# A change to a kernel

A Trainium2 kernel in raw Bass. Each change is traced through the code before it is run; then its result is given, and at the end why.

## The inputs

From the reference program:

~~~python
D_MODEL = 1024
BATCH = 1
SEQ = 512
DEPTH = 2
GRID_W = 64
CTX_LEN = 256
BLOCK_Q = 128
CHUNK = 128
ROPE_BASE = 10000.0
EPS = 1e-6
A_HEADS = 6
A_KV_HEADS = 2
A_GROUP = A_HEADS // A_KV_HEADS
A_HEAD_DIM = 64
A_WIDTH = A_HEADS * A_HEAD_DIM
B_GROUPS = 4
B_GROUP_DIM = 64
B_WIDTH = B_GROUPS * B_GROUP_DIM
C_HEADS = 4
C_QK_DIM = 48
C_V_DIM = 2 * C_QK_DIM
C_WIDTH = C_HEADS * C_V_DIM
MIX_WIDTH = A_WIDTH + B_WIDTH + C_WIDTH
IN_SIZES = (A_WIDTH, A_KV_HEADS * A_HEAD_DIM, A_KV_HEADS * A_HEAD_DIM,
            B_WIDTH, B_WIDTH,
            2 * C_HEADS * C_QK_DIM, 2 * C_HEADS * C_QK_DIM, C_WIDTH)
IN_WIDTH = 2304
D_FF = 2816
N_MOD = 9
kernel_name = "hymba_style_gqa_gmlp_diffattn_macaron_dit"
_drawn_inputs = setup_inputs
def setup_inputs(seed: int = 0) -> dict:
    key = jax.random.key(seed)
    ks = jax.random.split(key, 24)
    f32 = jnp.float32
    nrm = lambda k, shape, s: jax.random.normal(k, shape, f32) * s
    gain = lambda k, shape: 1.0 + 0.05 * jax.random.normal(k, shape, f32)
    return {
        "x": nrm(ks[0], (BATCH, SEQ, D_MODEL), 1.0),
        "c": nrm(ks[1], (BATCH, D_MODEL), 1.0),
        "ctx": nrm(ks[2], (BATCH, CTX_LEN, D_MODEL), 1.0),
        "c_ctx": nrm(ks[3], (D_MODEL,), 1.0),
        "w_mod": nrm(ks[4], (DEPTH, D_MODEL, N_MOD * D_MODEL), 0.5 * D_MODEL ** -0.5),
        "b_mod": nrm(ks[5], (DEPTH, N_MOD * D_MODEL), 0.02),
        "g_ffn1": gain(ks[6], (DEPTH, D_MODEL)),
        "w_ffn1_in": nrm(ks[7], (DEPTH, D_MODEL, 2 * D_FF), D_MODEL ** -0.5),
        "w_ffn1_out": nrm(ks[8], (DEPTH, D_FF, D_MODEL), D_FF ** -0.5),
        "g_mix": gain(ks[9], (DEPTH, D_MODEL)),
        "w_mix_in": nrm(ks[10], (DEPTH, D_MODEL, IN_WIDTH), D_MODEL ** -0.5),
        "w_mix_out": nrm(ks[11], (DEPTH, MIX_WIDTH, D_MODEL), MIX_WIDTH ** -0.5),
        "g_qnorm": gain(ks[12], (DEPTH, A_HEAD_DIM)),
        "g_knorm": gain(ks[13], (DEPTH, A_HEAD_DIM)),
        "g_vnorm": gain(ks[14], (DEPTH, B_WIDTH)),
        "w_spatial": nrm(ks[15], (DEPTH, B_GROUPS, CHUNK, CHUNK), CHUNK ** -0.5),
        "b_spatial": gain(ks[16], (DEPTH, B_GROUPS, CHUNK)),
        "lambda_vecs": nrm(ks[17], (DEPTH, 4, C_QK_DIM), 0.1),
        "g_subln": gain(ks[18], (DEPTH, C_V_DIM)),
        "g_ffn2": gain(ks[19], (DEPTH, D_MODEL)),
        "w_ffn2_in": nrm(ks[20], (DEPTH, D_MODEL, 2 * D_FF), D_MODEL ** -0.5),
        "w_ffn2_out": nrm(ks[21], (DEPTH, D_FF, D_MODEL), D_FF ** -0.5),
        "g_final": gain(ks[22], (D_MODEL,)),
    }
def setup_inputs(seed=0):
    import zlib
    import numpy as np
    out = dict(_drawn_inputs(seed))
    spreads = {}
    factors = {'g_ffn1': 5.155,
     'g_mix': 3.651,
     'g_qnorm': 8.0,
     'g_knorm': 8.0,
     'g_vnorm': 7.899,
     'b_spatial': 7.575,
     'g_subln': 21.244,
     'g_ffn2': 5.705}
    for name, (base, spread) in spreads.items():
        noise = np.random.default_rng([zlib.crc32(name.encode()), seed]).standard_normal(out[name].shape)
        drawn = base * np.exp(spread * noise) if base else spread * noise
        out[name] = __import__('jax').numpy.asarray(drawn.astype(out[name].dtype))
    for name, factor in factors.items():
        out[name] = (out[name] * factor).astype(out[name].dtype)
    return out
~~~

## The kernel

This version passes the check below. Parts that the changes do not touch are left out, as marked.

~~~python
from contextlib import ExitStack
import math
import numpy as np
import concourse.bass as bass
from concourse import mybir
F32 = mybir.dt.float32
F32R = mybir.dt.float32r
ALU = mybir.AluOpType
ACT = mybir.ActivationFunctionType
AX = mybir.AxisListType
ds = bass.ds
P = 128
D = 1024
KD = D // P
NLAT, NCTX = 512, 256
T = NLAT + NCTX
TT = T // P
TLAT = NLAT // P
DEPTH = 2
# ... lines 20 to 24 left out
HA, KVA, DA = 6, 2, 64
HC, DC, DV = 4, 48, 96
SLOT = 2048
IN_W = 2304
COLS = {"qa": 0, "ka": 384, "va": 512, "u": 640, "v": 896, "qc": 1152, "kc": 1536, "vc": 1920}
MIX_UNITS = ("v", "u", "va_vc", "vc", "qa", "qa_ka", "c0", "c1", "c2")
MIX_PIECES = {
# ... lines 32 to 36 left out
NMU = len(MIX_UNITS)
SC_A = DA ** -0.5
SC_C = DC ** -0.5
FFN_UNITS = sum(GROUPS) + 4 * len(GROUPS)
def mix_tiles(unit, last):
    return TLAT if last and unit in ("v", "u", "qa", "c0") else TT
# ... lines 43 to 49 left out
    last = l == DEPTH - 1
# ... lines 51 to 68 left out
        self.units, self.groups = [], []
# ... lines 70 to 75 left out
        self.n, self.ng, self.na = len(self.units), len(self.groups), HA * 2 * len(groups)
        self.nga = HA * len(groups)
# ... lines 78 to 87 left out
        for job in self.first_preps:
# ... lines 89 to 95 left out
    def job(self, i):
        return i if i < self.na else 2 * i - self.na
# ... lines 98 to 102 left out
        nk, k0 = self.keys(i)
# ... lines 104 to 121 left out
    last = l == DEPTH - 1
# ... lines 123 to 131 left out
        att = Attention(last)
# ... lines 133 to 138 left out
PHASES = plan_phases()
AT = []
# ... lines 141 to 148 left out
    units, tiles = 1, 0
    for kind, l, which in PHASES:
# ... lines 151 to 170 left out
    col, end = 256 * unit, 256 * unit + 256
# ... lines 172 to 182 left out
def build(nc, A, out):
    with ExitStack() as ctx:
        base = (nc.sbuf_base + 31) // 32 * 32
        top = nc.sbuf_usable_end
        def at(name, shape, dt, offset):
            n = 4
            for s in shape[1:]:
                n *= s
            assert base + offset + n <= top, (name, offset + n, top - base)
            return nc.alloc_sbuf_tensor_at(name, shape, dt, offset=base + offset)
        o = 0
        X = at("X", [P, KD, T], F32, o); o += 4 * KD * T
        XN_AT = o; o += 8 * KD * T
        R_AT = o; o += 16 * SLOT
        ST_AT = o; o += 8 * SLOT
        M_AT = o
        XN = at("XN", [P, 2, KD, T], F32R, XN_AT)
        XLOAD = at("XLOAD", [P, TT, D], F32, XN_AT)
        R = at("R", [P, 2, 2, SLOT], F32R, R_AT)
        ST = at("ST", [P, 2, SLOT], F32, ST_AT)
# ... lines 203 to 213 left out
        QA = at("QA", [P, TT, 512], F32, M_AT)
        QC = at("QC", [P, TT, 16, 64], F32, M_AT + 12288)
# ... lines 216 to 230 left out
        K1 = at("K1", [P, 2, T], F32R, R_AT + 24576)
        Q0 = at("Q0", [P, 2, T], F32R, M_AT + 73728)
# ... lines 233 to 238 stand in the diff
        OUTB = at("OUTB", [P, 4, D], F32, XN_AT)
        OJ = at("OJ", [P, 2, D], F32, XN_AT + 16384)
        GF = at("GF", [P, D], F32, XN_AT + 24576)
        o = M_AT + 73728 + 8 * T
        def const(name, shape, dt=F32):
            nonlocal o
            t = at(name, shape, dt, o)
            n = 4
            for s in shape[1:]:
                n *= s
            o += (n + 31) // 32 * 32
# ... lines 250 to 255 stand in the diff
        SCV = const("SCV", [P, KD, 2])
        MODS = const("MODS", [P, 18 * KD, 2])
        AA = const("AA", [P, KD, 2])
        GG = const("GG", [P, KD, 2])
        ROPA = const("ROPA", [P, 2, TLAT, DA])
        ROPC = const("ROPC", [P, 2, TLAT, DC])
        GQK = const("GQK", [P, 2, DA])
        GV = const("GV", [P, 256])
        GS = const("GS", [P, 1])
        RST = const("RST", [P, 8])
        MSQ = const("MSQ", [P, 8])
        MSS = const("MSS", [P, 8])
        SM = const("SM", [P, 64])
# ... lines 269 to 273 left out
        VSS = const("VSS", [P, 8])
# ... lines 275 to 279 left out
        FSS = const("FSS", [P, TLAT])
        FMS = const("FMS", [P, TLAT])
        FRS = const("FRS", [P, TLAT])
        PS = ctx.enter_context(nc.psum_tensor("PS", [P, 8, 512], F32))
        PF = PS[:, :, :].rearrange("p b n -> p (b n)")
        sems = {}
        def sem(name):
            s = ctx.enter_context(nc.semaphore(name))
            sems[name] = s
            return s
        w_landed = [sem("w_landed0"), sem("w_landed1")]
        w_hi, w_split, unit_done, evacuated = sem("w_hi"), sem("w_split"), sem("unit_done"), sem("evacuated")
        mw_landed = [sem("mw_landed0"), sem("mw_landed1")]
        ms_landed = [sem(f"ms_landed{i}") for i in range(3)]
        mr_done, mr_t = sem("mr_done"), sem("mr_t")
        ms_used, mac_done, acc_clear, fin_mm, mod_ready = (sem("ms_used"), sem("mac_done"), sem("acc_clear"),
# ... lines 296 to 302 stand in the diff
                                                          sem("xn_hi"), sem("xn_lo"), sem("ab_done"))
        cst, vrow_in, vec_t, vec_ev, scv_done = (sem("cst"), sem("vrow_in"), sem("vec_t"), sem("vec_ev"),
                                                 sem("scv_done"))
        x_in, xt_mm, xt_ev, rope_in, layer_in = (sem("x_in"), sem("xt_mm"), sem("xt_ev"), sem("rope_in"),
                                                 sem("layer_in"))
        mix_mm, mix_act, mix_lo = sem("mix_mm"), sem("mix_act"), sem("mix_lo")
        ws_t, ws_hi, ws_lo = sem("ws_t"), sem("ws_hi"), sem("ws_lo")
        v_sq, v_ms, v_rstd, v_n, v_hi, v_lo = (sem("v_sq"), sem("v_ms"), sem("v_rstd"), sem("v_n"), sem("v_hi"),
                                               sem("v_lo"))
# ... lines 312 to 316 left out
        s_mm, mx_done, ex_done, p_done, t_mm, t_hi, t_lo = (sem("s_mm"), sem("mx_done"), sem("ex_done"),
                                                            sem("p_done"), sem("t_mm"), sem("t_hi"), sem("t_lo"))
        pv_mm, y_hi, y_lo = sem("pv_mm"), sem("y_hi"), sem("y_lo")
# ... lines 320 to 333 left out
        BC = PF[:, 3072:3072 + T]
# ... lines 335 to 356 left out
            part, h, tiles, _ = att.groups[g]
            return part, h, slice(tiles[0] * P, (tiles[-1] + 1) * P), 6 + g % 2 if part == "A" else 6
# ... lines 359 to 364 stand in the diff
        def parts(p, l, which):
            u, e, h, m, n = AT[p].get("units", 0), AT[p].get("evac", 0), 0, 0, 0
            out_ = []
            slots = module_slots(l, which)
            for g, size in enumerate(GROUPS):
# ... lines 370 to 374 left out
        def count(p, key):
            return AT[p].get(key, 0)
# ... lines 377 to 383 left out
        def next_is_prefetched(p, u):
            nxt = u + 1
            if nxt >= TOTAL["units"]:
                return False
            return not any(ph[0] == "out" and AT[i]["units"] == nxt for i, ph in enumerate(PHASES))
# ... lines 389 to 394 left out
        def _(sp):
# ... lines 396 to 425 left out
            for p, (kind, l, which) in enumerate(PHASES):
# ... lines 427 to 468 left out
                if kind == "mix":
                    u0 = count(p, "units")
                    for w, name in enumerate(MIX_UNITS):
                        u = u0 + w
                        slot_free(u)
                        if len(MIX_PIECES[name]) == 1:
                            c0, n = MIX_PIECES[name][0]
# ... lines 476 to 482 left out
                        if w == 1:
                            products_done(sp, u0 - 1)
                            sp.dma_start(GQK[:, 0, :], A["g_qnorm"][l].partition_broadcast(P)).then_inc(layer_in, 16)
                            sp.dma_start(GQK[:, 1, :], A["g_knorm"][l].partition_broadcast(P)).then_inc(layer_in, 16)
                            sp.dma_start(GV[:, :], A["g_vnorm"][l].partition_broadcast(P)).then_inc(layer_in, 16)
                            sp.dma_start(WSR[:, :, :], A["w_spatial"][l].rearrange("g p q -> p g q")) \
                                .then_inc(layer_in, 16)
# ... lines 490 to 500 stand in the diff
                            sp.dma_start(dst[b * 64:(b + 1) * 64, 0:3, :], src).then_inc(w_landed[u % 2], 16)
                        src = w_mo[l, 384:640, cols].rearrange("(j r) c -> r j c", r=P)
                        sp.dma_start(dst[:, 3:5, :], src).then_inc(w_landed[u % 2], 16)
                        src = w_mo[l, 640:1024, cols].rearrange("(j r) c -> r j c", r=DV)
                        sp.dma_start(dst[0:DV, 5:9, :], src).then_inc(w_landed[u % 2], 16)
            products_done(sp, TOTAL["units"] - 1)
            sp.dma_start(GF[:, :], A["g_final"].partition_broadcast(P)).then_inc(gf_in, 16)
            for t in range(TLAT):
                sp.wait_ge(f_n, t + 1)
# ... lines 510 to 512 left out
        def _(pool):
# ... lines 514 to 520 left out
            for p, (kind, l, which) in enumerate(PHASES):
                if kind == "norm":
# ... lines 523 to 540 left out
                    nt = tok // P
                    pool.tensor_tensor(RST[:, 0:nt], MSQ[:, 0:nt], NEGH[:, 0:nt], ALU.pow).then_inc(rstd_done, 1)
                if kind == "mix":
                    last = l == DEPTH - 1
# ... lines 545 to 562 left out
        def dve_mix(dve, p, l, last, link, split_lo):
            u0, n0, lo0 = count(p, "units"), count(p, "mix_mm"), count(p, "mix_lo")
            ntq = TLAT if last else TT
            tok = NLAT if last else T
            n = lo = 0
            for w, name in enumerate(MIX_UNITS):
                if w + 1 < NMU:
                    split_lo(u0 + w + 1)
# ... lines 571 to 576 stand in the diff
                    dve.tensor_tensor(WST[:, 1, :, :], PS[:, 6, :].rearrange("p (g q) -> p g q", g=4),
                                      WST[:, 0, :, :].bitcast(F32), ALU.subtract).then_inc(ws_lo, 1)
                if name == "u":
                    dve.wait_ge(v_sq, count(p, "v_tiles") + ntq)
                    dve.tensor_scalar(VMS[:, 0:ntq], VSS[:, 0:ntq], 1.0 / 256, EPS, ALU.mult, ALU.add) \
# ... lines 582 to 654 left out
            sb, tb, hb, gb, cb = (count(p, k) for k in ("score", "tile", "half", "group", "yc"))
            def prep_lo(job):
                dst = prep_dst(job)
                for n, t0, m in prep_tiles(att, job):
                    dve.wait_ge(t_hi, hb + n + 1)
                    tok_ = slice(t0 * P, (t0 + m) * P)
                    for b in range(2):
                        rows = slice(64 * b, 64 * b + 64)
                        src = half_bank(n, m)[rows]
# ... lines 664 to 667 left out
                        else:
                            for half in ((rows,) if job[0] == "C" else (slice(0, 64), slice(64, 128))):
                                ins = dve.tensor_tensor(dst[b][half, 1, tok_], src,
                                                        dst[b][rows, 0, tok_].bitcast(F32), ALU.subtract)
# ... lines 672 to 682 stand in the diff
                dve.wait_ge(ex_done, sb + att.job(i) + nc_)
                link(dve.reciprocal(SM[:, 8 + j:8 + j + nc_], SM[:, 4 + j:4 + j + nc_]))
                if nc_ == 1:
                    dve.tensor_scalar(PB[:, pb, 0:nk], PB[:, pb, 0:nk], SM[:, 8 + j:9 + j], None, ALU.mult) \
                        .then_inc(p_done, 1)
                else:
                    link(dve.tensor_scalar(PB[:, 3, 0:nk], PB[:, 3, 0:nk], SM[:, 9 + j:10 + j], LM[:, 5:6],
                                           ALU.mult, ALU.mult))
                    dve.scalar_tensor_tensor(PB[:, pb, 0:nk], PB[:, pb, 0:nk], SM[:, 8 + j:9 + j],
                                             PB[:, 3, 0:nk], ALU.mult, ALU.subtract).then_inc(p_done, 1)
            for job in att.first_preps:
                prep_lo(job)
# ... lines 695 to 701 stand in the diff
                    part, h, toks, bank = y_places(att, g)
                    rows = slice(64 * (h // 3), 64 * (h // 3) + 64)
                    dve.wait_ge(y_hi, gb + g + 1)
                    dve.tensor_tensor(Y[rows, 1, h % 3, toks], PS[rows, bank, 0:2 * P],
                                      Y[rows, 0, h % 3, toks].bitcast(F32), ALU.subtract).then_inc(y_lo, 1)
                g = att.ends(i, 4)
                if g is not None and g >= att.nga:
                    dve.wait_ge(yst_mm, cb + g - att.nga + 1)
# ... lines 710 to 718 left out
                if g is not None and g >= att.nga:
                    part, h, toks, bank = y_places(att, g)
                    dve.wait_ge(y_hi, gb + g + 1)
                    dve.tensor_tensor(Y[0:DV, 1, 3 + h, toks], YSQ[0:DV, g % 2, :],
                                      Y[0:DV, 0, 3 + h, toks].bitcast(F32), ALU.subtract).then_inc(y_lo, 1)
                if 0 <= i < att.n:
                    g = att.units[i][2]
                    q0 = (att.units[i][3] % 2) * P
                    for n, a, m in att.parts(i):
                        dve.wait_ge(t_hi, hb + n + 1)
                        dve.tensor_tensor(PT[:, g % 2, 1, a:a + m, q0:q0 + P],
                                          half_bank(n, m).rearrange("p (k q) -> p k q", q=P),
# ... lines 731 to 739 stand in the diff
            b = ROT[:, 1, 0:heads * d].rearrange("p (h d) -> p h d", d=d)
            dve.tensor_tensor(a, x, cos.unsqueeze(1).broadcast_to([P, heads, d]), ALU.mult)
# ... lines 742 to 749 left out
        def pe_mix(pe, p, l, last, passes):
            u0, n0, lo0 = count(p, "units"), count(p, "mix_mm"), count(p, "mix_lo")
# ... lines 752 to 811 left out
            sb, tb, hb, gb, cb = (count(p, k) for k in ("score", "tile", "half", "group", "yc"))
# ... lines 813 to 827 left out
            def scores(i):
                part, h, g, t = att.units[i]
                nk, k0 = att.keys(i)
                if i == 0 or att.units[i - 1][:2] != (part, h):
                    pe.wait_ge(t_lo, hb + att.needs(i))
                for c in range(att.comps(i)):
                    b, n = att.score_buf(i, c), att.job(i) + c
                    if n >= 2:
                        pe.wait_ge(ex_done, sb + n - 1)
                    if part == "A":
                        q, k = prep_dst(("A", "q", h // 2))[h % 2], (K0, K1)[h // 3]
                    else:
                        q, k = c_q(h)[c], c_k(h)[c]
                    q = q[:, t * P:(t + 1) * P]
                    second = h % 2 if part == "A" else c
                    hi = slice(64 * second, 64 * second + 64)
                    for j0 in range(0, nk, 512):
                        jn = min(512, nk - j0)
                        dst = PF[:, b * 1024 + j0:b * 1024 + j0 + jn]
                        pe.matmul(dst, q[hi], k[hi, 1, k0 + j0:k0 + j0 + jn], start=True, stop=False)
                        ins = pe.matmul(dst, q, k[:, 0, k0 + j0:k0 + j0 + jn], start=False, stop=True)
                    ins.then_inc(s_mm, 1)
            def transposes(i, b):
                pe.wait_ge(p_done, tb + i + 1)
                nk, k0 = att.keys(i)
# ... lines 853 to 859 left out
            def values(g):
                part, h, tiles, final = att.groups[g]
                nk, k0 = att.keys(final)
# ... lines 863 to 868 left out
                rows = P if part == "A" else DV
# ... lines 870 to 879 left out
            for i in att.steps:
                if att.na <= i + 3 < att.n:
                    scores(i + 3)
                g, early = att.ends(i, 1), ("C", "q", 1) in att.preps.get(i, [])
                if g is not None and early:
# ... lines 885 to 894 stand in the diff
                    values(g)
                g = att.ends(i, 3)
                if g is not None and g >= att.nga:
                    pe.wait_ge(yr_done, cb + g - att.nga + 1)
                    if g == att.nga:
                        pe.wait_ge(y_lo, gb + g)
                    else:
                        pe.wait_ge(yn_done, cb + g - att.nga)
# ... lines 903 to 915 left out
        def _(act):
            def split_hi(u, it=None):
# ... lines 918 to 925 stand in the diff
                ins = act.activation(SCV[:, :, i], VEC[:, i * KD:(i + 1) * KD], ACT.Silu)
            ins.then_inc(scv_done, 1)
            for p, (kind, l, which) in enumerate(PHASES):
                last = l == DEPTH - 1
                if kind == "norm":
# ... lines 931 to 944 left out
                    for k in range(KD):
# ... lines 946 to 948 left out
                        ins = act.activation(NY[:, k % 2, 0:NLAT], NT[:, k % 2, 0:NLAT], ACT.Identity,
                                             scale=AA[:, k, 0:1], bias=MODS[:, shift + k, 0:1])
                        if both:
                            ins = act.activation(NY[:, k % 2, NLAT:T], NT[:, k % 2, NLAT:T], ACT.Identity,
                                                 scale=AA[:, k, 1:2], bias=MODS[:, shift + k, 1:2])
# ... lines 954 to 975 left out
                if kind == "mix":
                    u0, n0 = count(p, "units"), count(p, "mix_mm")
                    n = 0
                    for w, name in enumerate(MIX_UNITS):
                        if w + 1 < NMU:
                            split_hi(u0 + w + 1)
                        if name == "va_vc":
                            act.wait_ge(v_n, l + 1)
                            nt = TLAT if last else TT
                            act.activation(VN[:, 0, 0:nt, :], VF[:, 0:nt, :], ACT.Copy).then_inc(v_hi, 1)
                        for t in range(mix_tiles(name, last)):
# ... lines 987 to 992 left out
                            elif name == "va_vc":
                                act.activation(VA[:, 0, t, :], b[:, 0:128], ACT.Copy)
                                act.activation(VC[:, 0, t, 0:128], b[:, 128:256], ACT.Copy).then_inc(mix_act, 1)
                            elif name == "vc":
                                act.activation(VC[:, 0, t, 128:384], b, ACT.Copy).then_inc(mix_act, 1)
                            elif name == "qa":
                                act.activation(QA[:, t, 0:256], b, ACT.Copy).then_inc(mix_act, 1)
                            elif name == "qa_ka":
                                act.activation(QA[:, t, 256:512], b, ACT.Copy).then_inc(mix_act, 1)
                            else:
# ... lines 1003 to 1009 stand in the diff
                                act.activation(VJ[:, t, :], VF[:, t, :], ACT.Square,
                                               accum_out=VSS[:, t:t + 1]).then_inc(v_sq, 1)
                            n += 1
                        if name == "v":
                            act.wait_ge(ws_t, l + 1)
                            act.activation(WST[:, 0, :, :], PS[:, 6, :].rearrange("p (g q) -> p g q", g=4),
                                           ACT.Copy).then_inc(ws_hi, 1)
# ... lines 1017 to 1024 left out
                    sb, tb, hb, gb, cb = (count(p, k) for k in ("score", "tile", "half", "group", "yc"))
                    def prep_hi(job):
                        dst = prep_dst(job)
                        for n, t0, m in prep_tiles(att, job):
                            act.wait_ge(t_mm, hb + n + 1)
                            tok_ = slice(t0 * P, (t0 + m) * P)
                            for b in range(2):
                                rows = slice(64 * b, 64 * b + 64)
                                src = half_bank(n, m)[rows]
# ... lines 1034 to 1039 left out
                    def exps(i, c):
                        nk, k0 = att.keys(i)
                        b, pb, j = att.score_buf(i, c), att.prob_buf(i, c), att.col(i, c)
                        act.wait_ge(mx_done, sb + att.job(i) + c + 1)
# ... lines 1044 to 1051 stand in the diff
                        if 0 <= i + 2 < att.n:
                            exps(i + 2, 0)
                        g = att.ends(i, 3)
                        if g is not None:
                            part, h, toks, bank = y_places(att, g)
                            act.wait_ge(pv_mm, gb + g + 1)
                            if part == "A":
                                rows = slice(64 * (h // 3), 64 * (h // 3) + 64)
# ... lines 1060 to 1067 left out
                        if 0 <= i < att.n:
# ... lines 1069 to 1072 left out
                            for n, a, m in att.parts(i):
                                act.wait_ge(t_mm, hb + n + 1)
                                act.activation(PT[:, g % 2, 0, a:a + m, q0:q0 + P],
                                               half_bank(n, m).rearrange("p (k q) -> p k q", q=P),
                                               ACT.Copy).then_inc(t_hi, 1)
                        if att.na <= i + 2 < att.n:
# ... lines 1079 to 1084 stand in the diff
                            act.wait_ge(yn_done, cb + g - att.nga + 1)
                            act.activation(Y[0:DV, 0, 3 + h, toks], YSQ[0:DV, g % 2, :], ACT.Copy) \
# ... lines 1087 to 1094 stand in the diff
                act.wait_ge(f_t, t + 1)
                if t >= 2:
                    act.wait_ge(f_sq, t - 1)
                act.activation(OJ[:, t % 2, :], PF[:, 1024 * (t % 2):1024 * (t % 2) + D], ACT.Square,
                               accum_out=FSS[:, t:t + 1]).then_inc(f_sq, 1)
        @block.vector
        def _(dve):
            steps = [0]
            def link(ins):
                steps[0] += 1
                ins.then_inc(dve_step, 1)
# ... lines 1106 to 1114 stand in the diff
                dve.wait_ge(mac_done, piece + 1 if it is None else piece + 1 + 2 * it)
                for v in range(2):
                    col = SCV[:, k, v:v + 1] if it is None else SCV[:, ds(2 * it + k, 1), v:v + 1]
                    ins = dve.scalar_tensor_tensor(ACC[:, v, :], MW[:, slot, :], col, ACC[:, v, :], ALU.mult, ALU.add)
# ... lines 1119 to 1122 left out
            def finish_module(q, n, place=FN):
                dve.wait_ge(fin_mm, n + 1)
                dve.tensor_tensor(MODS[:, q * KD:(q + 1) * KD, :], place.rearrange("p (k v) -> p k v", v=2),
# ... lines 1126 to 1131 stand in the diff
            dve.tensor_copy(BM[:, 72:144], PS[:, 1, 128:200]).then_inc(vec_ev, 1)
            dve.wait_ge(vec_ev, 1)
            for k in range(KD):
                dve.wait_ge(xt_mm, k + 1)
                b = 2048 if k % 2 else 1024
                dve.tensor_copy(X[:, k, :], PF[:, b:b + T]).then_inc(xt_ev, 1)
# ... lines 1138 to 1147 left out
            for p, (kind, l, which) in enumerate(PHASES):
                last = l == DEPTH - 1
                if kind == "norm":
                    both = has_ctx("norm", l, which)
                    tok = T if both else NLAT
                    nt = tok // P
                    sc = (NMOD * l + 3 * which + 1) * KD
                    gcol = 16 + 16 * which + KD * l
                    dve.scalar_tensor_tensor(AA[:, :, :], MODS[:, sc:sc + KD, :], 1.0,
                                             VEC[:, gcol:gcol + KD].unsqueeze(2).broadcast_to([P, KD, 2]),
                                             ALU.add, ALU.mult).then_inc(ab_done, 1)
                    dve.wait_ge(st_mm, count(p, "stat") + 1)
# ... lines 1160 to 1165 stand in the diff
                            dve.wait_ge(ny_done, count(p, "ny") + k - 1)
                        dve.tensor_tensor(NT[:, k % 2, 0:tok], X[:, k, 0:tok], BC[:, 0:tok], ALU.mult) \
                            .then_inc(nt_done, 1)
# ... lines 1169 to 1180 left out
                if kind == "ffn":
# ... lines 1182 to 1185 left out
                    for g, part, u0, e0, h0, n, q in parts(p, l, which):
# ... lines 1187 to 1219 left out
                        for i in range(n):
# ... lines 1221 to 1228 left out
                            for b, lat, cx in ((0, a_lat, a_ctx), (1, b_lat, b_ctx)):
# ... lines 1230 to 1232 left out
                                if both:
                                    ins = dve.scalar_tensor_tensor(X[:, m, NLAT:T], cx, GG[:, m, 1:2],
                                                                   X[:, m, NLAT:T], ALU.mult, ALU.add)
                            ins.then_inc(evacuated, 1)
                if kind == "mix":
# ... lines 1238 to 1248 stand in the diff
                        ins = dve.scalar_tensor_tensor(X[:, m, 0:NLAT], a_lat, MODS[:, gate + m, 0:1],
                                                       X[:, m, 0:NLAT], ALU.mult, ALU.add)
                        if not last:
                            ins = dve.scalar_tensor_tensor(X[:, m, NLAT:T], a_ctx, MODS[:, gate + m, 1:2],
# ... lines 1253 to 1255 left out
            dve.tensor_scalar(FMS[:, :], FSS[:, :], 1.0 / D, EPS, ALU.mult, ALU.add).then_inc(f_ms, 1)
# ... lines 1257 to 1263 left out
        def _(pe):
# ... lines 1265 to 1330 left out
            for p, (kind, l, which) in enumerate(PHASES):
                last = l == DEPTH - 1
                if kind == "norm":
                    nt = (T if has_ctx("norm", l, which) else NLAT) // P
                    pe.wait_ge(mod_ready, count(p, "fin") + (norm_module(p) is None))
                    for a in range(3):
                        if a == 0:
                            pe.wait_ge(ss_done, count(p, "ss") + KD - 2)
                        else:
                            pe.wait_ge(sqa_done, count(p, "sqa") + a)
                        for t in range(nt):
# ... lines 1342 to 1351 stand in the diff
                if kind == "ffn":
                    both = has_ctx("ffn", l, which)
                    xl0 = AT[p]["xl"]
# ... lines 1355 to 1383 left out
                if kind == "out":
                    u0, e0 = count(p, "units"), count(p, "evac")
                    def y_part(hl, k, s):
                        if k < 3:
                            return Y[:, hl, k, stream(s)]
# ... lines 1389 to 1399 stand in the diff
                    if r or t >= 2:
                        if 4 * r + t - 2 < TLAT:
# ... lines 1402 to 1424 left out
def kernel(**inputs):
# ... lines 1426 to 1430 left out
    A = {name: nc.dram_tensor(name, a.shape, mybir.dt.from_np(a.dtype), kind="ExternalInput").ap()
# ... lines 1432 to 1435 left out
~~~

## The check

Each version is built for the chip and then run in the instruction-level simulator with its race detector on. The run must end, and the outputs must be finite and agree with the reference within bounds. A version can fail by a data race, a semaphore race, a deadlock, NaN or inf, wrong values, a read of memory that it has not written, or a refusal by the build. The simulator fills memory that was never written with NaN and refuses most reads of bytes that still belong to an earlier tile.

## Change 1, to the kernel above

~~~diff
--- before.py
+++ after.py
@@ -233,6 +233,8 @@
         Q1 = at("Q1", [P, 2, T], F32R, M_AT + 36864)
         QB = at("QB", [P, 2, 2, T], F32R, XN_AT + 3 * 4 * T)
         K23 = at("K23", [P, 2, 2, T], F32R, M_AT)
+        OST = at("OST", [P, 2, 9 * P], F32, M_AT)
+        OR = at("OR", [P, 2, 2, 9 * P], F32R, M_AT + 12288)
         PB = at("PB", [P, 4, T], F32, ST_AT)
         YRAW = at("YRAW", [P, 2, 2 * P], F32, ST_AT + 12288)
         YSQ = at("YSQ", [P, 2, 2 * P], F32, ST_AT + 14336)
@@ -250,6 +252,8 @@
             return t
         IDENT = const("IDENT", [P, P])
         ONE = const("ONE", [P, 1])
+        IDR = const("IDR", [P, P], F32R)
+        RSR = const("RSR", [P, 2, 8], F32R)
         NEGH = const("NEGH", [P, 48])
         VEC = const("VEC", [P, 80])
         BM = const("BM", [P, 18 * KD])
@@ -296,7 +300,7 @@
                                                            sem("fin_mm"), sem("mod_ready"))
         gate_ready = sem("gate_ready")
         silu_done, h_hi, h_lo = sem("silu_done"), sem("h_hi"), sem("h_lo")
-        sqa_done = sem("sqa_done")
+        sqa_done, rs_split = sem("sqa_done"), sem("rs_split")
         sq_done, ss_done, st_mm, ms_done, rstd_done = (sem("sq_done"), sem("ss_done"), sem("st_mm"),
                                                        sem("ms_done"), sem("rstd_done"))
         bc_mm, nt_done, ny_done, xn_hi, xn_lo, ab_done = (sem("bc_mm"), sem("nt_done"), sem("ny_done"),
@@ -359,6 +363,9 @@
         def prep_tiles(att, job):
             nt = TT if job[1] == "k" or att.ng > 20 else TLAT
             return [(att.half[job] + b, b * (nt // 2), nt // 2) for b in range(2)]
+        def stage_ring(u):
+            out_phase = any(ph[0] == "out" and 0 <= u - AT[i]["units"] < KD for i, ph in enumerate(PHASES))
+            return (OST, OR) if out_phase else (ST, R)
         def products_done(eng, u, it=None):
             name, value = UNIT_DONE[u] if u >= 0 else ("unit_done", u + 2)
             eng.wait_ge(sems[name], value if it is None else value + 2 * it)
@@ -490,11 +497,13 @@
                             sp.dma_start(LV[:, :, :], A["lambda_vecs"][l].partition_broadcast(P)).then_inc(layer_in, 16)
                 if kind == "out":
                     u0 = count(p, "units")
-                    sp.wait_ge(y_lo, count(p, "group"))
+                    att = Attention(l == DEPTH - 1)
+                    third = max(i for i, x in enumerate(att.units) if x[:2] == ("C", 2))
+                    sp.wait_ge(s_mm, count(p - 1, "score") + att.job(third) + 2)
                     for m in range(KD):
                         u = u0 + m
                         slot_free(u)
-                        dst = ST[:, u % 2, 0:9 * P].rearrange("p (k c) -> p k c", c=P)
+                        dst = OST[:, u % 2, :].rearrange("p (k c) -> p k c", c=P)
                         cols = slice(m * P, (m + 1) * P)
                         for b in range(2):
                             src = w_mo[l, b * 192:(b + 1) * 192, cols].rearrange("(j r) c -> r j c", r=DA)
@@ -571,6 +580,7 @@
                 tiles = mix_tiles(name, last)
                 if name == "v":
                     dve.wait_ge(layer_in, 80 * (l + 1))
+                    link(dve.tensor_scalar(GQK[:, 0, :], GQK[:, 0, :], SC_A, None, ALU.mult))
                     link(dve.tensor_tensor(LVP[:, :, :], LV[:, 0:4:2, :], LV[:, 1:4:2, :], ALU.mult))
                     dve.tensor_reduce(LM[:, 0:2], LVP[:, :, :], AX.X, ALU.add).then_inc(lam_v, 1)
                     dve.wait_ge(ws_hi, l + 1)
@@ -672,11 +682,10 @@
                     ins.then_inc(t_lo, 1)
             def maxima(i, c):
                 nk, k0 = att.keys(i)
-                scale = SC_A if i < att.na else SC_C
                 b, j = att.score_buf(i, c), att.col(i, c)
                 dve.wait_ge(s_mm, sb + att.job(i) + c + 1)
-                link(dve.tensor_reduce(SM[:, 12 + j:13 + j], PF[:, b * 1024:b * 1024 + nk], AX.X, ALU.max))
-                dve.tensor_scalar(SM[:, j:j + 1], SM[:, 12 + j:13 + j], -scale, None, ALU.mult).then_inc(mx_done, 1)
+                dve.tensor_reduce(SM[:, j:j + 1], PF[:, b * 1024:b * 1024 + nk], AX.X, ALU.max, negate=True) \
+                    .then_inc(mx_done, 1)
             def weights(i):
                 nk, k0 = att.keys(i)
                 nc_, pb, j = att.comps(i), att.prob_buf(i, 0), att.col(i, 0)
@@ -695,7 +704,7 @@
             for i in att.steps:
                 if 0 <= i + 1 < att.n:
                     weights(i + 1)
-                if 0 <= i + 3 < att.n:
+                if 0 <= i + 3 < att.na:
                     maxima(i + 3, 0)
                 g = att.ends(i, 4)
                 if g is not None and g < att.nga:
@@ -731,9 +740,12 @@
                                           PT[:, g % 2, 0, a:a + m, q0:q0 + P].bitcast(F32), ALU.subtract) \
                             .then_inc(t_lo, 1)
                 if att.na <= i + 3 < att.n:
+                    maxima(i + 3, 0)
                     maxima(i + 3, 1)
                 for job in att.preps.get(i, []):
                     prep_lo(job)
+                if i in (att.n - 1, att.n):
+                    split_lo(u0 + NMU + i - (att.n - 1))
         def rotate(dve, link, x, cos, sin, heads, d):
             m = d // 4
             a = ROT[:, 0, 0:heads * d].rearrange("p (h d) -> p h d", d=d)
@@ -885,10 +897,10 @@
                     values(g)
                 for job in att.preps.get(i, []):
                     prep(job)
+                if i + 4 < att.na:
+                    scores(i + 4)
                 if 0 <= i + 1 < att.n:
                     transposes(i + 1, 0)
-                if i + 4 < att.na:
-                    scores(i + 4)
                 if 0 <= i + 1 < att.n:
                     transposes(i + 1, 1)
                 if g is not None and not early:
@@ -918,8 +930,9 @@
                 act.wait_ge(w_landed[u % 2], LANDED[u] if it is None else LANDED[u] + 32 * it)
                 if u >= 2 or it is not None:
                     products_done(act, u - 2, it)
+                src, dst = stage_ring(u)
                 for r, a, b in UNIT_WORDS[u]:
-                    ins = act.activation(R[0:r, 0, u % 2, a:b], ST[0:r, u % 2, a:b], ACT.Copy)
+                    ins = act.activation(dst[0:r, 0, u % 2, a:b], src[0:r, u % 2, a:b], ACT.Copy)
                 ins.then_inc(w_hi, 1)
             act.wait_ge(vec_ev, 1)
             for i in range(2):
@@ -1003,7 +1016,8 @@
                                 for c0, h0, hn, j0, jn in c_pieces(int(name[1])):
                                     ins = act.activation(
                                         QC[:, t, h0:h0 + 2 * hn - 1:2, j0:j0 + jn],
-                                        b[:, c0:c0 + hn * jn].rearrange("p (h j) -> p h j", j=jn), ACT.Copy)
+                                        b[:, c0:c0 + hn * jn].rearrange("p (h j) -> p h j", j=jn), ACT.Copy,
+                                        scale=SC_C if h0 < 8 else 1.0)
                                 ins.then_inc(mix_act, 1)
                             if name == "v":
                                 act.wait_ge(mix_act, n0 + n + 1)
@@ -1044,8 +1058,7 @@
                         if c and i > att.na:
                             act.wait_ge(p_done, tb + i)
                         act.activation(PB[:, pb, 0:nk], PF[:, b * 1024:b * 1024 + nk], ACT.Exp,
-                                       scale=SC_A if i < att.na else SC_C, bias=SM[:, j:j + 1],
-                                       accum_out=SM[:, 4 + j:5 + j]).then_inc(ex_done, 1)
+                                       bias=SM[:, j:j + 1], accum_out=SM[:, 4 + j:5 + j]).then_inc(ex_done, 1)
                     for job in att.first_preps:
                         prep_hi(job)
                     for i in att.steps:
@@ -1079,6 +1092,8 @@
                             exps(i + 2, 1)
                         for job in att.preps.get(i, []):
                             prep_hi(job)
+                        if i in (att.n - 1, att.n):
+                            split_hi(u0 + NMU + i - (att.n - 1))
                         g = att.ends(i, 5)
                         if g is not None and g >= att.nga:
                             part, h, toks, bank = y_places(att, g)
@@ -1087,8 +1102,7 @@
                                 .then_inc(y_hi, 1)
                 if kind == "out":
                     u0 = count(p, "units")
-                    split_hi(u0)
-                    for m in range(KD):
+                    for m in range(1, KD):
                         if next_is_prefetched(p, u0 + m):
                             split_hi(u0 + m + 1)
             for t in range(TLAT):
@@ -1106,9 +1120,10 @@
                 dve.wait_ge(dve_step, steps[0])
             def split_lo(u, it=None):
                 dve.wait_ge(w_hi, u + 1 if it is None else u + 1 + 2 * it)
+                src, dst = stage_ring(u)
                 for r, a, b in UNIT_WORDS[u]:
-                    ins = dve.tensor_tensor(R[0:r, 1, u % 2, a:b], ST[0:r, u % 2, a:b],
-                                            R[0:r, 0, u % 2, a:b].bitcast(F32), ALU.subtract)
+                    ins = dve.tensor_tensor(dst[0:r, 1, u % 2, a:b], src[0:r, u % 2, a:b],
+                                            dst[0:r, 0, u % 2, a:b].bitcast(F32), ALU.subtract)
                 ins.then_inc(w_split, 1)
             def mod_piece(slot, k, piece, it=None):
                 dve.wait_ge(mw_landed[slot], 16 * (piece // 2 + 1) if it is None else 16 * (piece // 2 + 1) + 16 * it)
@@ -1126,6 +1141,8 @@
                                   BM[:, q * KD:(q + 1) * KD].unsqueeze(2).broadcast_to([P, KD, 2]), ALU.add) \
                     .then_inc(mod_ready, 1)
                 dve.wait_ge(mod_ready, n + 2)
+            dve.wait_ge(cst, 5)
+            dve.tensor_copy(IDR[:, :], IDENT[:, :])
             dve.wait_ge(vec_t, 1)
             dve.tensor_copy(VEC[:, :], PS[:, 0, 0:80]).then_inc(h_lo, 1)
             dve.tensor_copy(BM[:, 0:72], PS[:, 1, 0:72]).then_inc(mac_done, 1)
@@ -1160,6 +1177,10 @@
                     link(dve.tensor_reduce(MSS[:, 0:nt], MS7.rearrange("p (a t) -> p t a", t=8)[:, 0:nt, :], AX.X,
                                            ALU.add))
                     dve.tensor_scalar(MSQ[:, 0:nt], MSS[:, 0:nt], 1.0 / D, EPS, ALU.mult, ALU.add).then_inc(ms_done, 1)
+                    dve.wait_ge(rstd_done, count(p, "stat") + 1)
+                    link(dve.tensor_copy(RSR[:, 0, 0:nt], RST[:, 0:nt]))
+                    dve.tensor_tensor(RSR[:, 1, 0:nt], RST[:, 0:nt], RSR[:, 0, 0:nt].bitcast(F32), ALU.subtract) \
+                        .then_inc(rs_split, 1)
                     dve.wait_ge(bc_mm, count(p, "stat") + 1)
                     def scaled(k):
                         if k >= 2:
@@ -1238,11 +1259,10 @@
                     dve_mix(dve, p, l, last, link, split_lo)
                 if kind == "out":
                     u0, e0 = count(p, "units"), count(p, "evac")
-                    split_lo(u0)
                     gate = (NMOD * l + 5) * KD
                     for m in range(KD):
                         u = u0 + m
-                        if next_is_prefetched(p, u):
+                        if m >= 1 and next_is_prefetched(p, u):
                             split_lo(u + 1)
                         products_done(dve, u)
                         a_lat, a_ctx, b_ctx, b_lat = set_views((e0 + m) % 2)
@@ -1342,10 +1362,11 @@
                             src = SS[:, t * P:(t + 1) * P] if a == 0 else SQA[:, a - 1, t * P:(t + 1) * P]
                             ins = pe.matmul(MS7[:, 8 * a + t:8 * a + t + 1], src, ONE[:, :], start=True, stop=True)
                     ins.then_inc(st_mm, 1)
-                    pe.wait_ge(rstd_done, count(p, "stat") + 1)
+                    pe.wait_ge(rs_split, count(p, "stat") + 1)
                     for t in range(nt):
-                        ins = pe.matmul(BC[:, t * P:(t + 1) * P], RST[:, t:t + 1].broadcast_to([P, P]), IDENT[:, :],
-                                        start=True, stop=True)
+                        for hl in range(2):
+                            ins = pe.matmul(BC[:, t * P:(t + 1) * P], RSR[:, hl, t:t + 1].broadcast_to([P, P]),
+                                            IDR[:, :], start=hl == 0, stop=hl == 1)
                     ins.then_inc(bc_mm, 1)
                     if norm_module(p) is not None:
                         finish_module(count(p, "fin") - 1, FN5)
@@ -1389,11 +1410,15 @@
                         if k < 5:
                             return YB[:, hl, k - 3, stream(s)]
                         return Y[:, hl, k - 2, stream(s)]
+                    att = Attention(last)
+                    def y_made(k):
+                        n = att.nga if k < 5 else att.nga + (k - 4) * (att.ng - att.nga) // HC
+                        pe.wait_ge(y_lo, count(p - 1, "group") + n)
                     for m in range(KD):
                         slot = (u0 + m) % 2
                         unit(u0 + m, e0 + m, lambda k, s: y_part(0, k, s), lambda k, s: y_part(1, k, s), 9, not last,
-                             blocks=1, rows=lambda k: P if k < 5 else DV,
-                             col=lambda hl, k, b: R[:, hl, slot, k * P:(k + 1) * P])
+                             blocks=1, rows=lambda k: P if k < 5 else DV, wait_chunk=y_made if m == 0 else None,
+                             col=lambda hl, k, b: OR[:, hl, slot, k * P:(k + 1) * P])
             pe.wait_ge(evacuated, TOTAL["evac"])
             for r in range(2):
                 for t in range(TLAT):
~~~

### Trace

1. The hunks in order.
- OST and OR are added in the M area. IDR and RSR are constants of 512 and 64 bytes. Semaphore `rs_split` is added, and `stage_ring` picks the ring.
- SP's out phase waits on `s_mm` instead of `y_lo` and loads OST.
- `GQK[:, 0, :]` is scaled by SC_A. `maxima` becomes one negated reduce, and the C maxima of component 0 move later.
- DVE and ACT split out units 0 and 1 at steps n-1 and n. PE issues `scores(i + 4)` before `transposes(i + 1, 0)`.
- QC copies take a scale and Exp loses its scale. IDENT is copied to IDR, and the norm broadcast becomes two F32R matmuls.
- Out unit 0 gains `wait_chunk=y_made` and reads OR.

2. Space. M_AT = 24576+49152+32768+16384 = 122880, and constants start at M_AT+73728+6144 = 202752. The printed constants sum to 8608, giving 211360; the new ones bring 211936. The skill's SBUF page puts usable space near 208 KiB, 212992 bytes. Ten constant-area lines are left out, so the sum cannot be formed. The exact `nc.sbuf_usable_end` is not shown either. This risk stays open.

3. What lies under OST and OR? OST is 2·1152·4 = 9216 bytes at M+0. It covers QA (12288 bytes) and K23 (12288 bytes). OR is 4·1152·4 = 18432 bytes, M+12288 to M+30720, inside QC (M+12288 to M+36864). Q1 at M+36864 is clear. Homes of other buffers are left out. Y is 2·7·768·4 = 43008 bytes, and QB at XN_AT+9216 would fit over its C hi rows if Y sits in XN; that is only a consistency check.

4. Is K23 dead when SP loads OST? A uses K0 and K1, so the first C head, prepared while A runs, needs K23, and an alternating ring gives K23 to heads 0 and 2. `c_k` is not printed. SP waits for `att.job(third) + 2`, where `third` is the last unit of head 2. The increment for component c brings the count to job+c+1, so +2 means both components finished. PE matmuls complete in order, so every earlier K23 read is over. QA's transposes came earlier still on the same queue.

5. Is QC dead when ACT writes OR? ACT's first out split follows all its `prep_hi` calls, those for C having each waited `t_mm` for the transpose that read QC. DVE's rotation feeds those transposes. QC's last reader is therefore behind `act.wait_ge(t_mm, hb + n + 1)`.

6. Split counts. Step n-1 gives u0+9, out unit 0; step n gives unit 1. The out phase starts at m=1 and splits unit 2, up to the next phase's unit after m=7. Both engines issue the same sequence, so `w_hi` and `w_split` stay contiguous. ACT's unit 2 split needs out unit 0's products, which PE computes once unit 0 is split at step n-1. DVE evacuates m=0 before waiting for unit 2's `w_hi`. There is no cycle.

7. Ring change after out. The first ffn unit uses ST and R, where PB, YRAW and K1 lived. Its ACT split waits for products of out unit 6, after all `values` on PE. Its DMA goes through `slot_free`, whose body is left out; if it waits for the split two units back, DVE has passed attention by then. Out products read Y only after `y_lo`, behind the reads of YSQ.

8. Does out unit 0 begin too early in PSUM? It used to be held by SP's full `y_lo` wait. `y_made(0)` now asks only for A's groups. Two C score buffers cover banks 0 to 3, with last reads before `p_done`, which PE waited for. Transposed halves are read before `t_lo`, waited for by the value products as far as the elided lines show. PV uses bank 6 for C, and a set of 512+256+256+512 words suggests banks 0 to 5 for two sets. `set_views`, `half_bank` and the YST places are left out, so only this layout is inferred.

9. `y_made`. For k=5 it asks for nga plus one quarter of the C groups, for k=8 all ng. DVE increments `y_lo` in group order, so each head's two halves have landed. YB's writers are left out; DVE's in-order increments would cover its lo part. Unit 1 needs no wait, being later on PE. The `wait_chunk` parameter's call is also unseen.

10. PE reorder. `scores(i+4)` waits for `ex_done` through unit i+2. ACT produces that at the start of step i, from maxima of DVE step i-1. A new head's `t_lo` need may include preps of step i: PE issued those just before, and DVE reaches `prep_lo` after parts(i), transposed at step i-1. It does not need transposes(i+1), so the move creates no cycle.

11. Moved maxima. DVE keeps the order (i+3,0), (i+3,1). ACT needs them at step i+1. In step i DVE's `t_hi` wait depends on ACT's exps(i+2,0), whose maximum came at i-1. The boundary i=na-3 gives maxima(na,0) in the later spot and skips the earlier one, so none is doubled or lost.

12. SM columns. The reduce writes `SM[:, j:j + 1]` directly. Its former user, unit i+1 if the ring is two deep, has `ex_done` waited for in `weights(i+1)`. Removing SM 12+j removes its link. A negated maximum is precisely the bias wanted once scores are scaled.

13. Scales. `link` finishes GQK's scaling before later DVE reads, and `layer_in` 80·(l+1) covers the load. Each layer reloads GQK, so nothing compounds. For C, h0<8 marks q slots, k slots being 8 to 15. A stride-2 piece should not cross 7 to 8, because components are separate runs; `c_pieces` is left out. Rotation is linear. Both 0.125 and 48^-0.5 are applied once.

14. Norm broadcast. Pool's `rstd_done` precedes the RSR copies; `link` orders hi before lo, and `rs_split` increments once per norm. PE does start on hi and accumulates lo in the same 128 columns before the next t, so another start's bit clearing does no harm. Both operands are F32R. MS7 was read before `ms_done`. The next RSR write follows DVE's `bc_mm` wait.

15. IDR. `dve.wait_ge(cst, 5)` precedes the IDENT copy. The increments of `cst` are left out, so the value 5 cannot be checked. The copy precedes any `rs_split` on DVE's FIFO, so PE has it before use.

16. Weighing: no printed line shows a fault. The riskiest access is the OST load over K23, closed by `sp.wait_ge(s_mm, count(p - 1, "score") + att.job(third) + 2)`. Remaining doubts are space, the `cst` count, and norm scratch that might share M+0 to M+30720 while OR is read. The forecast is a pass.

Verdict before the run: it passes the check (chance of passing: 75 in 100).

### Result

The version passed the check.

## Why change 1 passed

A near version failed with a data race:

~~~text
RaceCondition: Single-core race (core 0)
READ(Y_79) without proper synchronization with prior op WRITE(Y_79) which is DVE instruction #977, but this READ is only synchronized with DVE instructions through #976.
Prior Instruction I-6124 : DVE TensorTensor wait:S[y_hi]>=29 out=[dt.float32r@Y_79_set+10240:[[10752, 96], [1, 256]]] in=[dt.float32@YSQ_91_set:[[512, 96], [1, 256]], dt.float32@Y_79_set+4864:[[10752, 96], [1, 256]]] op=AluOpType.subtract  update:S[y_lo]++1
[cut]
~~~

From that version to this one (the hunks that bear on the fault; 12 others are left out):

~~~diff
--- before.py
+++ after.py
@@ -1401,8 +1411,12 @@
                             return YB[:, hl, k - 3, stream(s)]
                         return Y[:, hl, k - 2, stream(s)]
+                    att = Attention(last)
+                    def y_made(k):
+                        n = att.nga if k < 5 else att.nga + (k - 4) * (att.ng - att.nga) // HC
+                        pe.wait_ge(y_lo, count(p - 1, "group") + n)
                     for m in range(KD):
                         slot = (u0 + m) % 2
                         unit(u0 + m, e0 + m, lambda k, s: y_part(0, k, s), lambda k, s: y_part(1, k, s), 9, not last,
-                             blocks=1, rows=lambda k: P if k < 5 else DV,
+                             blocks=1, rows=lambda k: P if k < 5 else DV, wait_chunk=y_made if m == 0 else None,
                              col=lambda hl, k, b: OR[:, hl, slot, k * P:(k + 1) * P])
             pe.wait_ge(evacuated, TOTAL["evac"])
~~~

The easiest place to break was the first `out` unit. SP used to start loading its weights only after `sp.wait_ge(y_lo, count(p, "group"))`, so those weights also held PE back until all of Y was written. The change replaces that wait with one on `s_mm`, and the splits now run inside attention. The weights can therefore be ready before the last rows of Y are.

In the passing version PE asks for Y itself: `y_made` waits on `y_lo`, passed as `wait_chunk=y_made if m == 0 else None`. In layer 0, A has 18 groups and C has 12, three per head. Chunks below 5 need 18, and chunks 5 to 8 need 21, 24, 27 and 30. Later units follow on PE.

The near version lacks only this among the lines that bear on Y. The write named in its message has `wait:S[y_hi]>=29` and offset 10240 = 5376 + 6·768 + 256. That is the lo half, C head 3, tokens from 256, which is group 28. The reader was ordered only through DVE #976. It is not named. Likely it is an `out` matmul reading chunk 8.

The rule comes from the message: a read must be synchronized with the prior write. The DVE write increments `y_lo`, and `y_made(8)` waits for 30, which includes it.

On a chip. No chip run of this version is shown, and a pass in the simulator leaves that open.

The trace in hindsight. The forecast was right. Step 9 decided it, by checking that `y_made` covers every Y chunk. Step 16 ranked the K23 overlay as riskiest, whereas the near run shows the Y handover was the delicate one.

Step 9's "each head's two halves have landed" is false for layer 0. A head there has three token groups, (30 − 18) / 4; two holds only for the last layer. The formula covers both.

Steps 2, 4, 7, 8, 9, 12, 13 and 15 leaned in part on left-out lines or a guess: space, `c_k`, `slot_free`, the PSUM places, the `wait_chunk` call, the column ring, `c_pieces` and the `cst` increments. The pass settles for the simulator that the build fits, that no race arises there, and that the norm scratch doubt of step 16 is empty.

To carry over. When a load's wait on a producer is moved earlier so that weights can be prefetched, check whether it also ordered the matmuls' other operand. If it did, find the consumer's own wait and recount its value for each chunk and layer.
